# A change to a kernel

A Trainium2 kernel in Tile for eight cores. Each change is traced through the code before it is run; then its result is given, and at the end why.

## The inputs

From the reference program:

~~~python
D_MODEL = 1024
BATCH = 1
SEQ = 512
DEPTH = 1
CHUNK = 64
EPS = 1e-6
A_HEADS = 8
A_KV_HEADS = 2
A_HEAD_DIM = 64
A_GROUP = A_HEADS // A_KV_HEADS
A_WINDOW = 128
A_WINDOW_CHUNKS = A_WINDOW // CHUNK
REL_BUCKETS = 32
REL_MAX_DIST = 128
B_HEADS = 4
B_KEY_DIM = 128
B_VAL_DIM = 128
B_CONV = 4
B_CONV_CH = 2 * B_HEADS * B_KEY_DIM + B_HEADS * B_VAL_DIM
MEM_LEN = 256
X_HEADS = 4
X_HEAD_DIM = 128
N_GROUPS = 4
EXPERTS_PER_GROUP = 8
N_EXPERTS = N_GROUPS * EXPERTS_PER_GROUP
TOP_K_IN_GROUP = 2
D_EXPERT = 256
IN_SIZES = (A_HEADS * A_HEAD_DIM, A_KV_HEADS * A_HEAD_DIM, A_KV_HEADS * A_HEAD_DIM,
            B_HEADS * B_KEY_DIM, B_HEADS * B_KEY_DIM, B_HEADS * B_VAL_DIM, B_HEADS * B_VAL_DIM,
            B_HEADS, B_HEADS, D_MODEL, D_MODEL)
IN_COLS = sum(IN_SIZES)
kernel_name = "hybrid_swa_gdn_hmoe_block"
~~~

The reference program's inputs, by name, type and shape, before any split over the cores:

~~~text
x: bfloat16 [1, 512, 1024]
mem: bfloat16 [1, 256, 1024]
rel_bias_table: bfloat16 [32, 8]
norm_mix_g: bfloat16 [1, 1024]
w_in: bfloat16 [1, 1024, 4872]
a_sink: bfloat16 [1, 8]
b_conv_w: bfloat16 [1, 4, 1536]
b_A_log: bfloat16 [1, 4]
b_dt_bias: bfloat16 [1, 4]
b_norm_g: bfloat16 [1, 128]
w_up_a: bfloat16 [1, 512, 1024]
w_up_b: bfloat16 [1, 512, 1024]
w_out: bfloat16 [1, 1024, 1024]
norm_x_g: bfloat16 [1, 1024]
norm_mem_g: bfloat16 [1, 1024]
w_cq: bfloat16 [1, 1024, 512]
w_ck: bfloat16 [1, 1024, 512]
w_cv: bfloat16 [1, 1024, 512]
w_co: bfloat16 [1, 512, 1024]
norm_ffn_g: bfloat16 [1, 1024]
w_group_router: bfloat16 [1, 1024, 4]
b_group_router: bfloat16 [1, 4]
w_expert_router: bfloat16 [1, 1024, 32]
b_expert_router: bfloat16 [1, 32]
w_exp_gate: bfloat16 [1, 32, 1024, 256]
w_exp_up: bfloat16 [1, 32, 1024, 256]
w_exp_down: bfloat16 [1, 32, 256, 1024]
norm_final_g: bfloat16 [1024]
~~~

## The kernel

This version passes the check below. Parts that the changes do not touch are left out, as marked.

~~~python
import numpy as np
import ml_dtypes
import concourse.bass as bass
from concourse import mybir
BF = mybir.dt.bfloat16
F32 = mybir.dt.float32
AF = mybir.ActivationFunctionType
ALU = mybir.AluOpType
AX = mybir.AxisListType
ALLC = ("core_a", "core_b", "hbm")
GROUPS = [list(range(8))]
NEG = -30000.0
def input_shard_spec():
    return {
        "rel_bias_table": (None, ALLC),
        "a_sink": (None, ALLC),
        "b_A_log": (None, ("core_a", "core_b")),
        "b_dt_bias": (None, ("core_a", "core_b")),
        "w_ck": (None, None, ALLC),
        "w_cv": (None, None, ALLC),
        "w_exp_gate": (None, ALLC, None, None),
        "w_exp_up": (None, ALLC, None, None),
        "w_exp_down": (None, ALLC, None, None),
    }
_THR = [1, 2, 3, 4, 5, 6, 7, 8, 12, 16, 23, 32, 46, 64, 91]
def _bucket(rel):
    n = abs(rel)
    return (16 if rel > 0 else 0) + sum(n >= t for t in _THR)
def _consts():
    i = np.arange(128)
    r, c = i[:, None], i[None, :]
    same = (r // 64) == (c // 64)
    mats = {}
    mats["ident"] = np.eye(128)
    mats["ones"] = np.ones((128, 128))
    mats["U1"] = same & (r <= c)
    mats["SEL"] = same & (r > c)
    ch = np.zeros((128, 2))
    ch[:64, 0] = 1
    ch[64:, 1] = 1
    mats["CH"] = ch
    mats["MS"] = np.where(same & (r > c), 0.0, NEG)
    mats["MIT"] = np.where(same & (r <= c), 0.0, NEG)
    mats["D16"] = (r // 16) == (c // 16)
    mats["B32T"] = ((r // 32) == (c // 32)) & (r // 16 % 2 == 0) & (c // 16 % 2 == 1)
    mats["B64T"] = same & (r // 32 % 2 == 0) & (c // 32 % 2 == 1)
    mats["J"] = np.eye(128)[::-1]
    q = 127 - r
    j = np.arange(256)[None, :]
    kc = (j - 128) // 64
    qc = q // 64
    valid = (kc == qc) | (kc == qc - 1)
    mats["MR"] = np.where(valid, 0.0, NEG)
    oh = np.zeros((128, 384))
    for t in range(383):
        oh[_bucket(t - 255), t] = 1.0
    mats["OH"] = oh
    mats["FOLD"] = (r % 64) == (c % 64)
    mats["TRI"] = (r % 64) < (c % 64)
    mats["IOTA"] = np.tile(np.arange(1, 65)[None, :], (128, 1))
    offs, cols, o = {}, [], 0
    for k, m in mats.items():
        m = np.asarray(m, dtype=np.float32)
        offs[k] = (o, m.shape[1])
        cols.append(m)
        o += m.shape[1]
    return np.concatenate(cols, axis=1).astype(ml_dtypes.bfloat16), offs
def kernel(tc, ins, outs):
    import contextlib
    nc = tc.nc
    V, S, T, P, Y = nc.vector, nc.scalar, nc.tensor, nc.gpsimd, nc.sync
    out = outs[0]
    cnp, coff = _consts()
    cdram = nc.inline_tensor(cnp, name="k_consts")
    pid = nc.sync.partition_id()
    ppid = nc.gpsimd.partition_id()
    ds = bass.ds
    with contextlib.ExitStack() as st:
        pool = st.enter_context(tc.sbuf_pool(name="main", bufs=1))
        work = st.enter_context(tc.sbuf_pool(name="work", bufs=2))
        psum = st.enter_context(tc.psum_pool(name="ps", bufs=4))
        dram = st.enter_context(tc.tile_pool(name="dr", bufs=1, space=bass.MemoryType.DRAM))
        mst = st.enter_context(contextlib.ExitStack())
        cur = [mst.enter_context(tc.sbuf_pool(name="mix", bufs=1))]
        lvp = mst.enter_context(tc.sbuf_pool(name="lvp", bufs=12))
        tmp = mst.enter_context(tc.sbuf_pool(name="tmp", bufs=3))
        SH = {"x0": "s0", "AT": "s0", "x1": "s1", "GLI": "s1", "x2t": "s2", "R": "s2", "x3t": "s3", "kdz": "s3"}
        def tl(shape, dt=BF, name=None):
            return cur[0].tile(shape, dt, name=name, **({"tag": SH[name]} if name in SH else {}))
        def pl(shape, dt=BF, name=None, tag=None):
            return pool.tile(shape, dt, name=name, **({"tag": tag} if tag else {}))
        cnt = [0]
        def ps(shape=(128, 512), dt=F32, tag="a"):
            cnt[0] += 1
            return psum.tile(list(shape), dt, name=f"ps{cnt[0]}", tag=tag, bufs={"a": 4, "b": 2, "c": 2}[tag])
        def bc(ap, shape):
            return ap.to_broadcast(shape)
        x = ins["x"][0]
        xt = [tl([128, 1024], name=n) for n in ("x0", "x1", "x2t", "x3t")]
        cst = pl([128, cnp.shape[1]], name="cst")
        n1 = coff["MS"][0]
        rows = pl([64, 128], name="rows")
        V.memset(rows[:], 0.0)
        Y.dma_start(out=xt[0][:], in_=x[0:128, :])
        S.dma_start(out=cst[:, 0:n1], in_=cdram[:, 0:n1])
        for t in range(1, 4):
            Y.dma_start(out=xt[t][:], in_=x[t * 128:(t + 1) * 128, :])
        P.dma_start(out=rows[0:8, :], in_=ins["norm_mix_g"][0, :].rearrange("(a b) -> a b", b=128))
        phb = ppid // 2
        cw_ = ins["b_conv_w"][0]
        for j in range(3):
            P.dma_start(out=rows[40 + 4 * j:44 + 4 * j, :], in_=cw_[:, ds(phb * 128 + 512 * j, 128)])
        scl = tl([128, 4], name="scl")
        P.dma_start(out=scl[:, 1:2], in_=ins["b_A_log"][0, :].partition_broadcast(128))
        P.dma_start(out=scl[:, 2:3], in_=ins["b_dt_bias"][0, :].partition_broadcast(128))
        S.dma_start(out=cst[:, n1:], in_=cdram[:, n1:])
        def C(n, lo=0, hi=None):
            o, w = coff[n]
            hi = w if hi is None else hi
            return cst[:, o + lo:o + hi]
        ident = C("ident")
        hb = pid // 2
        win = ins["w_in"][0].rearrange("(k p) n -> p k n", p=128)
        wtm = tl([128, 8, 66], name="wtm")
        wk = tl([128, 8, 128], name="wk")
        wq = tl([128, 8, 128], name="wq")
        wv = tl([128, 8, 128], name="wv")
        wz = tl([128, 8, 128], name="wz")
        wsq = tl([128, 8, 64], name="wsq")
        wsk = tl([128, 8, 64], name="wsk")
        wg = tl([128, 8, 2, 128], name="wg")
        Y.dma_start(out=wtm[:, :, 64:65], in_=win[:, :, ds(hb + 2816, 1)])
        Y.dma_start(out=wtm[:, :, 65:66], in_=win[:, :, ds(hb + 2820, 1)])
        Y.dma_start(out=wtm[:, :, 0:64], in_=win[:, :, ds((pid // 4) * 64 + 640, 64)])
        Y.dma_start(out=wk[:], in_=win[:, :, ds(hb * 128 + 1280, 128)])
        Y.dma_start(out=wq[:], in_=win[:, :, ds(hb * 128 + 768, 128)])
        Y.dma_start(out=wv[:], in_=win[:, :, ds(hb * 128 + 1792, 128)])
# ... lines 138 to 143 left out
        P.dma_start(out=tabl[:], in_=ins["rel_bias_table"][:, :])
        P.dma_start(out=scl[:, 0:1], in_=ins["a_sink"][0, :].partition_broadcast(128))
        for i, n in ((1, "norm_x_g"), (2, "norm_mem_g"), (3, "norm_ffn_g")):
            P.dma_start(out=rows[i * 8:(i + 1) * 8, :], in_=ins[n][0, :].rearrange("(a b) -> a b", b=128))
        P.dma_start(out=rows[32:40, :], in_=ins["norm_final_g"][:].rearrange("(a b) -> a b", b=128))
        P.dma_start(out=rows[52:53, :], in_=ins["b_norm_g"][:, :])
# ... lines 150 to 179 left out
        for e in range(4):
            Y.dma_start(out=weg[:, e], in_=ins["w_exp_gate"][0, e].rearrange("(k p) n -> p k n", p=128))
        def const(val, name, p=128):
            t_ = pl([p, 1], F32, name=name)
            V.memset(t_[:], val)
            return t_
# ... lines 186 to 192 left out
        for i in range(14):
            T.matmul(pw[:], wz0[:, 0:128], wz0[:], start=True, stop=True)
        def gains(lo, hi, name):
            pt = ps([128, 64], BF, tag="b")
            T.transpose(pt[:], rows[:], ident[0:64, 0:64])
            c_ = pl([128, 64], F32, name=name)
            V.tensor_copy(c_[:, lo:hi], pt[:, lo:hi])
            return c_
# ... lines 201 to 204 left out
        def newton_rsqrt(dst, xv, n, scale, add, nm):
            v = work.tile([128, 8], F32, name="nv" + nm, tag="nv")
            V.tensor_scalar(v[:, 0:n], xv, scale, add, ALU.mult, ALU.add)
            y = work.tile([128, 8], F32, name="ny" + nm, tag="ny")
            t_ = work.tile([128, 8], F32, name="nt" + nm, tag="nt")
# ... lines 210 to 212 left out
            for it in range(3):
                V.tensor_tensor(t_[:, 0:n], y[:, 0:n], y[:, 0:n], ALU.mult)
                V.scalar_tensor_tensor(t_[:, 0:n], t_[:, 0:n], -0.5, v[:, 0:n], ALU.mult, ALU.mult)
                V.scalar_tensor_tensor(y[:, 0:n] if it < 2 else dst, t_[:, 0:n], 1.5, y[:, 0:n], ALU.add, ALU.mult)
            return v
        cg = gains(0, 8, "cg")
        def hnorm(src, t, dst, rs, g, tag):
            h = work.tile([128, 1024], BF, name="h", tag="h")
            V.tensor_scalar(h[:], src[:], rs, None, ALU.mult)
            pp = ps([128, 8, 128], BF, tag=tag)
            for k in range(8):
                T.transpose(pp[:, k, :], h[:, k * 128:(k + 1) * 128], ident)
            V.tensor_tensor(dst, pp[:], bc(g.unsqueeze(2), [128, 8, 128]), ALU.mult)
        def ssq(src, col, eng):
            junk = work.tile([128, 1024], BF, name="junk", tag="junk")
            if eng == "S":
                S.activation(junk[:], src[:], AF.Square, accum_out=ssx[:, col:col + 1])
            else:
                V.tensor_tensor_reduce(junk[:], src[:], src[:], 1.0, 0.0, ALU.mult, ALU.add, ssx[:, col:col + 1])
        for t in range(4):
            ssq(xt[t], t, "S" if t != 1 else "V")
            lnv = work.tile([128, 1], F32, name="lnv")
            S.activation(lnv[:], ssx[:, t:t + 1], AF.Ln, bias=eps[:], scale=1.0 / 1024)
# ... lines 236 to 241 left out
        for j in (1, 0, 2):
            P.tensor_tensor(dcv[:, j], bc(ident.unsqueeze(1), [128, 4, 128]),
                            bc(cols[:, 40 + 4 * j:44 + 4 * j].unsqueeze(2), [128, 4, 128]), ALU.mult)
        eA = tl([128, 1], F32, name="eA")
        S.activation(eA[:], scf[:, 1:2], AF.Exp)
        neA = tl([128, 1], F32, name="neA")
        V.tensor_scalar(neA[:], eA[:], -1.0, None, ALU.mult)
        def proj(w, tag, m=128):
            p_ = ps([m, 512], tag=tag)
            for k in range(8):
                T.matmul(p_[:], w(k), hT[:, k, :], start=(k == 0), stop=(k == 7))
            return p_
# ... lines 254 to 259 left out
        mab = tl([128, 4], F32, name="mab")
        V.tensor_single_scalar(mab[:], xa[:], 0.0, ALU.max)
        nab = tl([128, 4], F32, name="nab")
        V.scalar_tensor_tensor(nab[:], mab[:], -2.0, xa[:], ALU.mult, ALU.add)
# ... lines 264 to 266 left out
        NS = mybir.DependencyInfo(mybir.DependencyClass.NoSync, mybir.DependencyReason.DATA)
        def after(i, j):
            tc.add_manual_dep(i.ins, j.ins.name, NS, reason="act table order")
            return i
# ... lines 271 to 280 left out
        for nm, w, ci in (("k", wk, 1), ("q", wq, 0), ("v", wv, 2)):
# ... lines 282 to 284 left out
            if nm == "q":
                V.tensor_copy(raw[:, 4:516], p_[:])
            else:
                S.copy(raw[:, 4:516], p_[:])
            pc = ps(tag="a")
            for i in range(4):
                T.matmul(pc[:], dcv[:, ci, i, :], raw[:, 1 + i:513 + i], start=(i == 0), stop=(i == 3))
            th = tmp.tile([128, 512], BF, name=f"th{nm}", tag="t")
# ... lines 293 to 297 left out
        GU = tl([128, 4, 128], name="GU")
        GS = tl([128, 4, 128], name="GS")
# ... lines 300 to 312 left out
        pD = ps([128, 4, 128], tag="c")
        T.matmul(pD[:], C("U1"), GS[:], start=True, stop=False)
        T.matmul(pD[:], ident, bc(C("MS").unsqueeze(1), [128, 4, 128]), start=False, stop=True)
        dec = tl([128, 4, 128], name="dec")
        after(S.activation(dec[:], pD[:], AF.Exp), tblA)
        pDT = ps([128, 4, 128], tag="c")
        T.matmul(pDT[:], C("SEL"), GU[:], start=True, stop=False)
        T.matmul(pDT[:], ident, bc(C("MIT").unsqueeze(1), [128, 4, 128]), start=False, stop=True)
        decT = tl([128, 4, 128], name="decT")
        after(S.activation(decT[:], pDT[:], AF.Exp), tblA)
# ... lines 323 to 326 left out
        sqk = tmp.tile([128, 512], BF, name="sqk", tag="t")
# ... lines 328 to 350 left out
        for t in range(4):
            T.transpose(pLT[:, t, :], Lf[:, t, :], ident)
        def bm(n):
            return bc(C(n).unsqueeze(1), [128, 4, 128])
        N1 = tl([128, 4, 128], name="N1")
        V.tensor_tensor(N1[:], Lf[:], bm("D16"), ALU.mult)
        N1T = tl([128, 4, 128], name="N1T")
        V.tensor_tensor(N1T[:], pLT[:], bm("D16"), ALU.mult)
        def mm4(l, r):
            p_ = ps([128, 4, 128])
            for t in range(4):
                T.matmul(p_[:, t, :], l[:, t, :], r[:, t, :], start=True, stop=True)
            return p_
        def lv(nm):
            return lvp.tile([128, 4, 128], BF, name=nm, tag="lv")
        def evac(p_, nm, eng):
            d = lv(nm)
            if eng == "S":
                S.copy(d[:], p_[:])
            else:
                V.tensor_copy(d[:], p_[:])
            return d
        def evadd(p_, a, nm):
            d = lv(nm)
            V.tensor_tensor(d[:], p_[:], a[:], ALU.add)
            return d
# ... lines 377 to 379 left out
        N2T = evac(mm4(N1, N1T), "N2T", "V")
        P.tensor_tensor(X1[:], N1[:], bm("ident"), ALU.add)
        P.tensor_tensor(Y1[:], N1T[:], bm("ident"), ALU.add)
        LTs = tl([128, 4, 128], name="LTs")
        S.copy(LTs[:], pLT[:])
        N4 = evac(mm4(N2T, N2), "N4", "S")
        N4T = evac(mm4(N2, N2T), "N4T", "S")
# ... lines 387 to 411 left out
        GLI = tl([128, 8, 128], name="GLI")
        P.tensor_tensor(GLI[:], bc(ident.unsqueeze(1), [128, 8, 128]), bc(gcols[:, 8:16].unsqueeze(2), [128, 8, 128]), ALU.mult)
        R = tl([128, 4, 256], name="R")
        kdz = tl([128, 4, 2, 128], name="kdz")
        pk = ps([128, 4, 128], BF, tag="c")
        for t in range(4):
            T.transpose(pk[:, t, :], kT[:, t * 128:(t + 1) * 128], ident)
        pv = ps([128, 4, 128], BF, tag="c")
        for t in range(4):
            T.transpose(pv[:, t, :], vT[:, t * 128:(t + 1) * 128], ident)
        ktm = tl([128, 4, 128], name="ktm")
        S.copy(ktm[:], pk[:])
        vtm = tl([128, 4, 128], name="vtm")
        S.copy(vtm[:], pv[:])
        P.tensor_tensor(R[:, :, 0:128], vtm[:], bc(crv[:].unsqueeze(2), [128, 4, 128]), ALU.mult)
        P.tensor_tensor(R[:, :, 128:256], ktm[:], bc(crk[:].unsqueeze(2), [128, 4, 128]), ALU.mult)
        for j in range(2):
            P.tensor_tensor(kdz[:, :, j, :], ktm[:], bc(kds[:, :, j:j + 1], [128, 4, 128]), ALU.mult)
        qg = tl([128, 512], name="qg")
        P.tensor_tensor(qg[:], qT[:], gamB[:], ALU.mult)
# ... lines 432 to 441 left out
        p_ = proj(lambda k: wsq[:, k, :], "b", 64)
        aq = tl([64, 512], name="aq")
        S.activation(aq[:], p_[:], AF.Copy, scale=0.125)
        p_ = proj(lambda k: wsk[:, k, :], "b", 64)
# ... lines 446 to 451 left out
        bdr = dram.tile([1, 384], BF, name="bdr")
# ... lines 453 to 457 left out
        p_ = proj(lambda k: wz[:, k, :], "b")
        thz = tmp.tile([128, 512], BF, name="thz", tag="t")
        after(S.activation(thz[:], p_[:], AF.Tanh, scale=0.5), tblA)
        zz = tmp.tile([128, 512], BF, name="zz", tag="t")
# ... lines 462 to 468 left out
        for g in range(2):
            p_ = proj(lambda k: wg[:, k, g, :], "b")
            tg = tmp.tile([128, 512], BF, name="tg", tag="t")
# ... lines 472 to 483 left out
        PT_ = tl([128, 4, 2, 128], name="PT_")
        pya = ps([64, 512], tag="b")
        pes = tl([128, 4, 256], name="pes")
        for hf in range(2):
            p_ = ps([128, 2, 256], tag="c")
            for i in range(2):
                t = 2 * hf + i
                lo = 128 if t == 0 else 0
                T.matmul(p_[:, i, lo:], C("J"), rev[:, lo:], start=True, stop=False)
                T.matmul(p_[:, i, lo:], aq[:, t * 128:(t + 1) * 128], ak[:, t * 128 - 128 + lo:(t + 1) * 128], start=False, stop=True)
                V.reduce_max(mx[:, t:t + 1], p_[:, i, lo:], axis=AX.X)
            hs = slice(2 * hf, 2 * hf + 2)
            V.tensor_scalar(nmx[:, hs], mx[:, hs], scf[:, 0:1], -1.0, ALU.max, ALU.mult)
            for i in range(2):
                t = 2 * hf + i
                lo = 128 if t == 0 else 0
                after(S.activation(pes[:, t, lo:], p_[:, i, lo:], AF.Exp, bias=nmx[:, t:t + 1], accum_out=sm[:, t:t + 1]), tblA)
        V.tensor_scalar(es[:], nmx[:], scf[:, 0:1], None, ALU.add)
# ... lines 502 to 504 left out
        for t in range(4):
            lo = 128 if t == 0 else 0
            V.tensor_scalar(pes[:, t, lo:], pes[:, t, lo:], sm[:, t:t + 1], None, ALU.mult)
            i0 = 1 if t == 0 else 0
            ptp = ps([128, 2, 128], BF, tag="c")
            for i in range(i0, 2):
                T.transpose(ptp[:, i, :], pes[:, t, i * 128:(i + 1) * 128], ident)
            S.copy(PT_[:, t, i0:, :], ptp[:, i0:, :])
            for i in range(i0, 2):
                T.matmul(pya[:, t * 128:(t + 1) * 128], av[:, t - 1 + i, :], PT_[:, t, i, :], start=(i == i0), stop=(i == 1))
        senda = tl([64, 512], name="senda")
        S.copy(senda[:], pya[:])
        recva = pl([64, 8, 64], name="recva")
        with tc.collective(replica_groups=GROUPS, shared_outs=[recva[:]], sems=1) as cc:
# ... lines 519 to 531 left out
        AT = tl([128, 8, 128], name="AT")
        for hf in range(2):
            p_ = ps([128, 2, 256])
            for i in range(2):
                t = hf * 2 + i
                T.matmul(p_[:, i, :], wn[:, t, :], kdz[:, t].rearrange("p a b -> p (a b)"), start=True, stop=False)
                T.matmul(p_[:, i, :], ident, GLI[:, 2 * t:2 * t + 2, :].rearrange("p a b -> p (a b)"), start=False, stop=True)
            (S.copy if hf == 0 else V.tensor_copy)(AT[:, hf * 4:hf * 4 + 4, :].rearrange("p a b -> p (a b)"),
                                                   p_[:].rearrange("p a b -> p (a b)"))
        CT = tl([128, 4, 128], name="CT")
        p_ = ps([128, 4, 128])
        for t in range(4):
            T.matmul(p_[:, t, :], wn[:, t, :], aqkT[:, t, :], start=True, stop=False)
            T.matmul(p_[:, t, :], ident, qg[:, t * 128:(t + 1) * 128], start=False, stop=True)
        S.copy(CT[:], p_[:])
        Sn = [None]
        for n in range(7):
            p_ = ps([128, 128], tag="a")
            t, j = n // 2, n % 2
            T.matmul(p_[:], kdz[:, t, j, :], u0[:, t, :], start=True, stop=(n == 0))
            if n > 0:
                T.matmul(p_[:], AT[:, n, :], Sn[n][:], start=False, stop=True)
            s_ = tl([128, 128], name=f"S{n + 1}")
            V.tensor_copy(s_[:], p_[:])
# ... lines 556 to 561 left out
        for hf in range(2):
            cs_ = slice(hf * 256, hf * 256 + 256)
            po = ps([128, 256], tag="c")
            for tt in range(2):
                t = hf * 2 + tt
                T.matmul(po[:, tt * 128:(tt + 1) * 128], u0[:, t, :], aqkT[:, t, :], start=True, stop=False, skip_group_check=True)
                for j in range(2):
                    n = 2 * t + j
                    if n > 0:
                        T.matmul(po[:, (2 * tt + j) * 64:(2 * tt + j + 1) * 64], Sn[n][:], CT[:, t, j * 64:(j + 1) * 64], start=False, stop=True, skip_group_check=True)
            osq = tmp.tile([128, 256], BF, name="osq", tag="t")
            S.activation(osq[:], po[:], AF.Square)
            pn = ps([128, 256], tag="b")
            T.matmul(pn[:], C("ones"), sqq[:, cs_], start=True, stop=False)
            T.matmul(pn[:], C("ones"), osq[:], start=False, stop=True)
            lno = tmp.tile([128, 256], F32, name="lno", tag="t4")
            after(S.activation(lno[:], pn[:], AF.Ln, bias=epso[:], scale=1.0 / 128), tblB)
            ro = tmp.tile([128, 256], BF, name="ro", tag="t")
            after(S.activation(ro[:], lno[:], AF.Exp, scale=-0.5), tblB)
            oz = tmp.tile([128, 256], BF, name="oz", tag="t")
            V.tensor_tensor(oz[:], po[:], zg[:, cs_], ALU.mult)
            V.tensor_tensor(sendb[:, cs_], oz[:], ro[:], ALU.mult)
        with tc.collective(replica_groups=GROUPS, shared_outs=[recvb[:]], sems=1) as cc:
            inc = cc.remote_dma_broadcast_einops(recvb[:], sendb[:], remote_sem=cc.sems[0], rearrange="R p (S t) -> S p R t")
            cc.wait_inc(cc.sems[0], inc, acquire=[recvb[:]])
        mT = tl([128, 8, 256], name="mT")
        for t in range(2):
            ssq(memt[t], 4 + t, "V")
        newton_rsqrt(rsx[:, 4:6], ssx[:, 4:6], 2, 1.0 / 1024, 1e-6, "m")
        for t in range(2):
            hnorm(memt[t], t, mT[:, :, t * 128:(t + 1) * 128], rsx[:, 4 + t:5 + t], cols[:, 16:24], "b")
        kvs = tl([64, 256], name="kvs")
        p_ = ps([64, 256], tag="b")
        for k in range(8):
            T.matmul(p_[:], wck[:, k, :], mT[:, k, :], start=(k == 0), stop=(k == 7))
        V.tensor_copy(kvs[:], p_[:])
        p_ = ps([128, 2, 64], tag="b")
        for t in range(2):
            for k in range(8):
                T.matmul(p_[:, t, :], mT[:, k, t * 128:(t + 1) * 128], wcv[:, k, :], start=(k == 0), stop=(k == 7))
        vvs = tl([128, 2, 64], name="vvs")
        V.tensor_copy(vvs[:], p_[:])
        kg = dram.tile([8, 64, 256], BF, name="kg")
        vrec = pl([128, 2, 8, 64], name="vrec")
        with tc.collective(replica_groups=GROUPS, shared_outs=[kg[:], vrec[:]], sems=2) as cc:
            i1 = cc.remote_dma_broadcast_einops(kg[:], kvs[:], remote_sem=cc.sems[0], repeat="R p f -> S R p f")
            i2 = cc.remote_dma_broadcast_einops(vrec[:], vvs[:], remote_sem=cc.sems[1], repeat="R p i f -> S p i R f")
            cc.wait_inc(cc.sems[0], i1, acquire=[kg[:]])
            cc.wait_inc(cc.sems[1], i2, acquire=[vrec[:]])
        KT = pl([128, 4, 256], name="KT")
        P.dma_start(out=KT[:], in_=kg[:].rearrange("(h r) p f -> (r p) h f", r=2))
        xTo = pl([128, 8, 64], name="xTo")
        p_ = ps([128, 4, 128], BF, tag="b")
        for i in range(4):
            T.transpose(p_[:, i, :], xo[:, i * 128:(i + 1) * 128], ident)
        V.tensor_copy(xTo[:].rearrange("p (h i) t -> p i h t", h=2), p_[:].rearrange("p i (h t) -> p i h t", h=2))
        wrf = pl([128, 8, 36], F32, name="wrf")
        V.tensor_tensor(wrf[:], wr[:], bc(cols[:, 24:32].unsqueeze(2), [128, 8, 36]), ALU.mult)
        pA = ps([128, 8, 64], tag="b")
        for m in range(8):
            for r in range(8):
                T.matmul(pA[:, m, :], wupa[:, r, m * 128:(m + 1) * 128], recva[:, r, :], start=(r == 0), stop=(r == 7))
        ma = pl([128, 8, 64], name="ma")
        V.tensor_tensor(ma[:], pA[:], recvG[:, 0], ALU.mult)
        xoP = pl([128, 512], name="xoP")
        P.tensor_copy(xoP[:], xo[:])
        mst.close()
        cur[0] = st.enter_context(tc.sbuf_pool(name="late", bufs=1, reuse_waits="tile"))
        weu = tl([128, 4, 8, 256], name="weu")
        wed = tl([128, 4, 2, 1024], name="wed")
        for e in range(4):
            Y.dma_start(out=weu[:, e], in_=ins["w_exp_up"][0, e].rearrange("(k p) n -> p k n", p=128))
        for e in range(4):
            Y.dma_start(out=wed[:, e], in_=ins["w_exp_down"][0, e].rearrange("(k p) n -> p k n", p=128))
        mg = tl([128, 8, 64], name="mg")
        mb = tl([128, 8, 64], name="mb")
        for hf in range(2):
            ms = slice(hf * 4, hf * 4 + 4)
            pB = ps([128, 4, 64], tag="a")
            for m in range(4):
                for h in range(4):
                    T.matmul(pB[:, m, :], wupb[:, h, (hf * 4 + m) * 128:(hf * 4 + m + 1) * 128], recvb[:, 2 * h, :], start=(h == 0), stop=(h == 3))
            V.tensor_tensor(mb[:, ms], pB[:], recvG[:, 1, ms], ALU.mult)
            V.tensor_tensor(mg[:, ms], mb[:, ms], ma[:, ms], ALU.add)
        x1 = tl([128, 8, 64], F32, name="x1")
        p_ = ps([128, 8, 64], tag="a")
        for m in range(8):
            for k in range(8):
                T.matmul(p_[:, m, :], wout[:, k, m * 128:(m + 1) * 128], mg[:, k, :], start=(k == 0), stop=(k == 7))
        V.tensor_tensor(x1[:], p_[:], xTo[:], ALU.add)
        sq = tl([128, 8, 64], name="sq1")
        S.activation(sq[:], x1[:], AF.Square)
        xg = tl([128, 8, 64], name="xg1")
        V.tensor_tensor(xg[:], x1[:], bc(cols[:, 8:16].unsqueeze(2), [128, 8, 64]), ALU.mult)
        pn = ps([128, 64], tag="b")
        for k in range(8):
            T.matmul(pn[:], C("ones"), sq[:, k, :], start=(k == 0), stop=(k == 7))
        ln1 = tl([128, 64], F32, name="ln1")
        after(S.activation(ln1[:], pn[:], AF.Ln, bias=epsc[:], scale=128.0 / 1024), tblB)
        rs1 = tl([128, 64], F32, name="rs1")
        after(S.activation(rs1[:], ln1[:], AF.Exp, scale=-0.5), tblB)
        p_ = ps([128, 4, 64], tag="a")
        for m in range(4):
            for k in range(8):
                T.matmul(p_[:, m, :], wcq[:, k, m * 128:(m + 1) * 128], xg[:, k, :], start=(k == 0), stop=(k == 7))
        cq = tl([128, 4, 64], name="cq")
        V.tensor_tensor(cq[:], p_[:], bc(rs1[:].unsqueeze(1), [128, 4, 64]), ALU.mult)
        px = ps([128, 512], tag="c")
        T.matmul(px[:], ident, xoP[:], start=True, stop=False, skip_group_check=True)
        psc = ps([128, 2, 256], tag="a")
        for h in range(4):
            T.matmul(psc[(h // 2) * 64:(h // 2) * 64 + 64, h % 2, :], cq[:, h, :], KT[:, h, :], start=True, stop=True)
        for h in range(2):
            for k in range(8):
                T.matmul(px[h * 64:(h + 1) * 64, :], mg[:, k, :], wout[:, k, h * 512:(h + 1) * 512], start=False, stop=False, skip_group_check=True)
        cm = tl([128, 2], F32, name="cm")
        V.tensor_reduce(cm[:], psc[:], AX.X, ALU.max, negate=True)
        csm = tl([128, 2], F32, name="csm")
        ce = tl([128, 2, 256], name="ce")
        for h in range(2):
            after(S.activation(ce[:, h, :], psc[:, h, :], AF.Exp, bias=cm[:, h:h + 1], accum_out=csm[:, h:h + 1]), tblB)
        V.reciprocal(csm[:], csm[:])
        for h in range(2):
            V.tensor_scalar(ce[:, h, :], ce[:, h, :], csm[:, h:h + 1], None, ALU.mult)
        p_ = ps([128, 2, 2, 128], BF, tag="a")
        for h in range(2):
            for i in range(2):
                T.transpose(p_[:, h, i, :], ce[:, h, i * 128:(i + 1) * 128], ident)
        cT = tl([128, 2, 2, 128], name="cT")
        V.tensor_copy(cT[:], p_[:])
        p_ = ps([128, 4, 64], tag="a")
        for h in range(4):
            for i in range(2):
                T.matmul(p_[:, h, :], vrec[:, i, 2 * h:2 * h + 2, :].rearrange("p a b -> p (a b)"), cT[:, h % 2, i, (h // 2) * 64:(h // 2) * 64 + 64], start=(i == 0), stop=(i == 1))
        co = tl([128, 4, 64], name="co")
# ... lines 697 to 701 left out
        for h in range(2):
            for k in range(4):
                T.matmul(px[h * 64:(h + 1) * 64, :], co[:, k, :], wco[:, k, h * 512:(h + 1) * 512], start=False, stop=(k == 3), skip_group_check=True)
        x2 = tl([128, 8, 64], F32, name="x2")
        V.tensor_tensor(x2[:], p2[:], x1[:], ALU.add)
        ss2 = tl([128, 1], F32, name="ss2")
        sqj = tl([128, 512], name="sqj")
# ... lines 709 to 716 left out
        after(S.activation(rs2[:], ln2[:], AF.Exp, scale=-0.5), tblB)
        h3 = tl([128, 512], name="h3")
        V.scalar_tensor_tensor(h3[:], px[:], rs2[:], gF[:], ALU.mult, ALU.mult)
        p_ = ps([64, 36], tag="a")
        for k in range(8):
            T.matmul(p_[:], x2[:, k, :], wrf[:, k, :], start=(k == 0), stop=(k == 7))
        lg = tl([64, 36], F32, name="lg")
        V.scalar_tensor_tensor(lg[:], p_[:], rs2[0:64, :], rb[:], ALU.mult, ALU.add)
        ngm = tl([64, 1], F32, name="ngm")
        V.tensor_reduce(ngm[:], lg[:, 0:4], AX.X, ALU.max, negate=True)
        ge = tl([64, 4], F32, name="ge")
        gsum = tl([64, 1], F32, name="gsum")
        after(S.activation(ge[:], lg[:, 0:4], AF.Exp, bias=ngm[:], accum_out=gsum[:]), tblB)
        mk = tl([64, 4], F32, name="mk")
        V.tensor_scalar(mk[:], lg[:, 0:4], ngm[:], 0.0, ALU.add, ALU.is_lt)
        el = tl([64, 4, 8], F32, name="el")
        V.scalar_tensor_tensor(el[:], bc(mk[:].unsqueeze(2), [64, 4, 8]), -1e30, lg[:, 4:36].rearrange("p (a b) -> p a b", a=4), ALU.mult, ALU.add)
        elf = el[:].rearrange("p a b -> p (a b)")
        m8 = tl([64, 8], F32, name="m8")
        V.max(m8[:], elf)
        nm0 = tl([64, 1], F32, name="nm0")
        V.tensor_scalar(nm0[:], m8[:, 0:1], -1.0, None, ALU.mult)
        ex = tl([64, 32], F32, name="ex")
        after(S.activation(ex[:], elf, AF.Exp, bias=nm0[:]), tblB)
        e2 = tl([64, 1], F32, name="e2")
        lastB = after(S.activation(e2[:], m8[:, 1:2], AF.Exp, bias=nm0[:]), tblB)
        dn = tl([64, 1], F32, name="dn")
        V.scalar_tensor_tensor(dn[:], e2[:], 1.0, gsum[:], ALU.add, ALU.mult)
        V.reciprocal(dn[:], dn[:])
        sel = tl([64, 32], F32, name="sel")
        V.tensor_scalar(sel[:], elf, m8[:, 1:2], dn[:], ALU.is_ge, ALU.mult)
        cb = tl([64, 32], name="cb")
        V.tensor_tensor(cb[:], sel[:], ex[:], ALU.mult)
        tblC = after(S.preload_act_table_set("exp_and_others"), lastB)
        recv2 = tl([128, 8, 512], name="recv2")
        recvc = tl([128, 8, 4], name="recvc")
        with tc.collective(replica_groups=GROUPS, shared_outs=[recv2[:], recvc[:]], sems=2) as cc:
            i1 = cc.remote_dma_broadcast_einops(recv2[:], h3[:], remote_sem=cc.sems[0], repeat="R p f -> S p R f")
            i2 = 0
            for h in range(2):
                i2 += cc.remote_dma_broadcast_einops(recvc[h * 64:(h + 1) * 64], cb[:], remote_sem=cc.sems[1], rearrange="R p (S e) -> S p R e")
            cc.wait_inc(cc.sems[0], i1, acquire=[recv2[:]])
            cc.wait_inc(cc.sems[1], i2, acquire=[recvc[:]])
        mask = tl([128, 8, 4], name="mask")
        V.tensor_single_scalar(mask[:], recvc[:], 0.0, ALU.is_gt)
        pp = ps([128, 9, 4], tag="b")
        T.matmul(pp[:, 0:8, :], C("TRI")[0:64, :], mask[0:64], start=True, stop=False, skip_group_check=True)
        for r in range(8):
            T.matmul(pp[:, r + 1:, :], C("ones")[0:64, :], bc(mask[0:64, r:r + 1, :], [64, 8 - r, 4]), start=False, stop=(r == 7), skip_group_check=True)
        pos = tl([128, 8, 4], name="pos")
        V.scalar_tensor_tensor(pos[:], pp[:, 0:8, :], 1.0, mask[:], ALU.add, ALU.mult)
        posf = tl([128, 8, 4], F32, name="posf")
        most = tl([128, 1], I32, name="most")
        Pm = tl([128, 8, 4, 64], name="Pm")
        GT = tl([128, 8, 256], name="GT")
        cws = tl([128, 2], F32, name="cws")
        PTT = tl([128, 2, 512], name="PTT")
        Yb = tl([128, 2, 1024], name="Yb")
        hid = tl([128, 4, 2, 64], name="hid")
        the = [tl([128, 2, 128], name=f"the{j}") for j in range(2)]
        a1 = [tl([128, 2, 128], F32, name=f"a1{j}") for j in range(2)]
        part = tl([128, 8, 512], name="part")
        recv3 = tl([128, 8, 8, 64], name="recv3")
        tanhC = []
        def experts(first):
            for r in range(8):
                V.tensor_tensor(Pm[:, r], bc(C("IOTA").unsqueeze(1), [128, 4, 64]), bc(pos[:, r].unsqueeze(2), [128, 4, 64]), ALU.is_equal)
            if first:
                V.scalar_tensor_tensor(posf[:], pp[:, 0:8, :], 1.0, mask[:], ALU.add, ALU.mult)
                V.tensor_reduce(most[:], pp[:, 8, :], AX.X, ALU.max)
            pg = [ps([128, 2, 256], tag="a") for _ in range(4)]
            for r in range(8):
                for m in range(4):
                    for h in range(2):
                        hs = slice(h * 64, (h + 1) * 64)
                        T.matmul(pg[2 * h + m // 2][:, m % 2, :], recv2[hs, r, m * 128:(m + 1) * 128], Pm[hs, r].rearrange("p a b -> p (a b)"),
                                 start=(r == 0 and m % 2 == 0), stop=(r == 7), skip_group_check=True)
            for i in range(4):
                (S.copy if i % 2 == 0 else V.tensor_copy)(GT[:, 2 * i:2 * i + 2, :], pg[i][:])
            pcw = ps([128, 2, 4], tag="b")
            for j in range(2):
                for r in range(8):
                    T.matmul(pcw[:, j, :], Pm[0:64, r, 2 * j:2 * j + 2, :].rearrange("p a b -> p (a b)"), recvc[0:64, r, :], start=(r == 0), stop=(r == 7))
            pcf = pcw[:].rearrange("p a b -> p (a b)")
            V.tensor_scalar(cws[0:64, :], pcf[0:64, 0:7:6], 0.5, None, ALU.mult)
            V.tensor_scalar(cws[64:128, :], pcf[64:128, 1:8:6], 0.5, None, ALU.mult)
            ptt = ps([128, 2, 512], BF, tag="c")
            for j in range(2):
                for r in range(8):
                    T.transpose(ptt[:, j, r * 64:(r + 1) * 64], Pm[0:64, r, 2 * j:2 * j + 2, :].rearrange("p a b -> p (a b)"), ident[0:64, 0:64])
            S.copy(PTT[:], ptt[:])
            for j in range(2):
                pe_ = ps([128, 2, 4, 64], tag="b")
                for e2_ in range(2):
                    e = 2 * j + e2_
                    for m in range(4):
                        w = weg if m < 2 else weu
                        for k in range(8):
                            T.matmul(pe_[:, e2_, m, :], w[:, e, k, (m % 2) * 128:(m % 2 + 1) * 128], GT[:, k, e * 64:(e + 1) * 64], start=(k == 0), stop=(k == 7))
                gv = pe_[:, :, 0:2, :].rearrange("p e m s -> p e (m s)")
                uv = pe_[:, :, 2:4, :].rearrange("p e m s -> p e (m s)")
                th_i = S.activation(the[j][:], gv, AF.Tanh, scale=0.5)
                if first:
                    tanhC.append(after(th_i, tblC))
                V.scalar_tensor_tensor(a1[j][:], the[j][:], 1.0, gv, ALU.add, ALU.mult)
                V.tensor_tensor(hid[:, 2 * j:2 * j + 2].rearrange("p e m s -> p e (m s)"), a1[j][:], uv, ALU.mult)
                for c in range(2):
                    py = ps([128, 512], tag="a")
                    for e2_ in range(2):
                        e = 2 * j + e2_
                        for f in range(2):
                            T.matmul(py[e2_ * 64:(e2_ + 1) * 64, :], hid[:, e, f, :], wed[:, e, f, c * 512:(c + 1) * 512], start=(f == 0), stop=(f == 1), skip_group_check=True)
                    if c == 0:
                        S.activation(Yb[:, j, c * 512:(c + 1) * 512], py[:], AF.Copy, scale=cws[:, j:j + 1])
                    else:
                        V.tensor_scalar(Yb[:, j, c * 512:(c + 1) * 512], py[:], cws[:, j:j + 1], None, ALU.mult)
            for m in range(8):
                p_ = ps([128, 512], tag="a")
                for j in range(2):
                    T.matmul(p_[:], Yb[:, j, m * 128:(m + 1) * 128], PTT[:, j, :], start=(j == 0), stop=(j == 1))
                if not first:
                    V.tensor_tensor(part[:, m, :], p_[:], part[:, m, :], ALU.add)
                else:
                    (S.copy if m % 2 == 0 else V.tensor_copy)(part[:, m, :], p_[:])
        experts(True)
        nmost = nc.values_load(most[0:1, 0:1], min_val=0, max_val=512)
        with tc.If(nmost > 64):
            with tc.For_i(0, (nmost - 1) // 64):
                V.tensor_scalar(posf[:], posf[:], -64.0, None, ALU.add)
                V.tensor_copy(pos[:], posf[:])
                experts(False)
        tblD = S.preload_act_table_set("natural_log_exp_and_others")
        with tc.collective(replica_groups=GROUPS, shared_outs=[recv3[:]], sems=1) as cc:
            tot = 0
            for m in range(8):
                tot += cc.remote_dma_broadcast_einops(recv3[:, :, m, :], part[:, m, :], remote_sem=cc.sems[0], rearrange="R p (S t) -> S p R t")
            cc.wait_inc(cc.sems[0], tot, acquire=[recv3[:]])
        p_ = ps([128, 8, 64], tag="c")
        for r in range(8):
            T.matmul(p_[:], ident, recv3[:, r], start=(r == 0), stop=(r == 7))
        x3 = tl([128, 8, 64], F32, name="x3")
        V.tensor_tensor(x3[:], p_[:], x2[:], ALU.add)
        sq3 = tl([128, 8, 64], name="sq3")
        S.activation(sq3[:], x3[:], AF.Square)
        xg3 = tl([128, 8, 64], F32, name="xg3")
        V.tensor_tensor(xg3[:], x3[:], bc(cols[:, 32:40].unsqueeze(2), [128, 8, 64]), ALU.mult)
        pn = ps([128, 64], tag="b")
        for k in range(8):
            T.matmul(pn[:], C("ones"), sq3[:, k, :], start=(k == 0), stop=(k == 7))
        ln3 = tl([128, 64], F32, name="ln3")
        after(S.activation(ln3[:], pn[:], AF.Ln, bias=eps[:], scale=1.0 / 1024), tblD)
        rs3 = tl([128, 64], F32, name="rs3")
        after(S.activation(rs3[:], ln3[:], AF.Exp, scale=-0.5), tblD)
        yT = tl([128, 8, 64], name="yT")
        V.tensor_tensor(yT[:], xg3[:], bc(rs3[:].unsqueeze(1), [128, 8, 64]), ALU.mult)
        pt = ps([128, 512], BF, tag="c")
        for k in range(8):
            h = k // 4
            T.transpose(pt[h * 64:(h + 1) * 64, (k % 4) * 128:(k % 4 + 1) * 128], yT[:, k, :], ident)
        yo = tl([128, 512], name="yo")
        V.tensor_copy(yo[:], pt[:])
        recv4 = tl([128, 8, 512], name="recv4")
        with tc.collective(replica_groups=GROUPS, shared_outs=[recv4[:]], sems=1) as cc:
            inc = cc.remote_dma_broadcast_einops(recv4[:], yo[:], remote_sem=cc.sems[0], repeat="R p f -> S p R f")
            cc.wait_inc(cc.sems[0], inc, acquire=[recv4[:]])
        for h in range(2):
            (Y if h == 0 else S).dma_start(out=out[0].rearrange("(r p) (h f) -> h p r f", p=64, h=2)[h], in_=recv4[h * 64:(h + 1) * 64])
~~~

## The check

Each version is built for the chip and then run in the instruction-level simulator with its race detector on. The run must end, and the outputs must be finite and agree with the reference within bounds. A version can fail by a data race, a semaphore race, a deadlock, NaN or inf, wrong values, a read of memory that it has not written, or a refusal by the build. The simulator fills memory that was never written with NaN and refuses most reads of bytes that still belong to an earlier tile. Tile gives a tile its slot at its first write; tiles of one tag take their slots in the order in which the code first writes them, while other ready work may be reordered; a deadlock over slots is found when the kernel is built.

## Change 1, to the kernel above

~~~diff
--- before.py
+++ after.py
@@ -84,7 +84,8 @@
         cur = [mst.enter_context(tc.sbuf_pool(name="mix", bufs=1))]
         lvp = mst.enter_context(tc.sbuf_pool(name="lvp", bufs=12))
         tmp = mst.enter_context(tc.sbuf_pool(name="tmp", bufs=3))
-        SH = {"x0": "s0", "AT": "s0", "x1": "s1", "GLI": "s1", "x2t": "s2", "R": "s2", "x3t": "s3", "kdz": "s3"}
+        SH = {"x0": "s0", "AT": "s0", "x1": "s1", "GLI": "s1", "x2t": "s2", "R": "s2", "x3t": "s3", "kdz": "s3",
+              "xa1": "v0", "x3": "v0", "sq1": "v1", "sq3": "v1", "xg1": "v2", "yT": "v2", "h3": "v3", "yo": "v3"}
         def tl(shape, dt=BF, name=None):
             return cur[0].tile(shape, dt, name=name, **({"tag": SH[name]} if name in SH else {}))
         def pl(shape, dt=BF, name=None, tag=None):
@@ -627,6 +628,8 @@
         P.tensor_copy(xoP[:], xo[:])
         mst.close()
         cur[0] = st.enter_context(tc.sbuf_pool(name="late", bufs=1, reuse_waits="tile"))
+        xtra = tl([128, 8, 512], name="xtra")
+        P.memset(xtra[:], 0.0)
         weu = tl([128, 4, 8, 256], name="weu")
         wed = tl([128, 4, 2, 1024], name="wed")
         for e in range(4):
@@ -643,7 +646,7 @@
                     T.matmul(pB[:, m, :], wupb[:, h, (hf * 4 + m) * 128:(hf * 4 + m + 1) * 128], recvb[:, 2 * h, :], start=(h == 0), stop=(h == 3))
             V.tensor_tensor(mb[:, ms], pB[:], recvG[:, 1, ms], ALU.mult)
             V.tensor_tensor(mg[:, ms], mb[:, ms], ma[:, ms], ALU.add)
-        x1 = tl([128, 8, 64], F32, name="x1")
+        x1 = tl([128, 8, 64], F32, name="xa1")
         p_ = ps([128, 8, 64], tag="a")
         for m in range(8):
             for k in range(8):
@@ -764,7 +767,7 @@
         for r in range(8):
             T.matmul(pp[:, r + 1:, :], C("ones")[0:64, :], bc(mask[0:64, r:r + 1, :], [64, 8 - r, 4]), start=False, stop=(r == 7), skip_group_check=True)
         pos = tl([128, 8, 4], name="pos")
-        V.scalar_tensor_tensor(pos[:], pp[:, 0:8, :], 1.0, mask[:], ALU.add, ALU.mult)
+        V.scalar_tensor_tensor(pos[:], pp[:, 0:8, :], 41.0, mask[:], ALU.add, ALU.mult)
         posf = tl([128, 8, 4], F32, name="posf")
         most = tl([128, 1], I32, name="most")
         Pm = tl([128, 8, 4, 64], name="Pm")
@@ -778,12 +781,12 @@
         part = tl([128, 8, 512], name="part")
         recv3 = tl([128, 8, 8, 64], name="recv3")
         tanhC = []
-        def experts(first):
+        pos2 = tl([128, 8, 4], name="pos2")
+        Pm2 = part[:, :, 0:256].rearrange("p r (e s) -> p r e s", e=4)
+        def slots(Pm, pos):
             for r in range(8):
                 V.tensor_tensor(Pm[:, r], bc(C("IOTA").unsqueeze(1), [128, 4, 64]), bc(pos[:, r].unsqueeze(2), [128, 4, 64]), ALU.is_equal)
-            if first:
-                V.scalar_tensor_tensor(posf[:], pp[:, 0:8, :], 1.0, mask[:], ALU.add, ALU.mult)
-                V.tensor_reduce(most[:], pp[:, 8, :], AX.X, ALU.max)
+        def experts(first, Pm):
             pg = [ps([128, 2, 256], tag="a") for _ in range(4)]
             for r in range(8):
                 for m in range(4):
@@ -832,19 +835,27 @@
                         V.tensor_scalar(Yb[:, j, c * 512:(c + 1) * 512], py[:], cws[:, j:j + 1], None, ALU.mult)
             for m in range(8):
                 p_ = ps([128, 512], tag="a")
+                onS = first and m % 3 == 2
                 for j in range(2):
-                    T.matmul(p_[:], Yb[:, j, m * 128:(m + 1) * 128], PTT[:, j, :], start=(j == 0), stop=(j == 1))
-                if not first:
-                    V.tensor_tensor(part[:, m, :], p_[:], part[:, m, :], ALU.add)
+                    T.matmul(p_[:], Yb[:, j, m * 128:(m + 1) * 128], PTT[:, j, :], start=(j == 0), stop=(j == 1 and not onS))
+                if onS:
+                    T.matmul(p_[:], ident, xtra[:, m, :], start=False, stop=True)
+                    S.copy(part[:, m, :], p_[:])
                 else:
-                    (S.copy if m % 2 == 0 else V.tensor_copy)(part[:, m, :], p_[:])
-        experts(True)
+                    V.tensor_tensor((part if first else xtra)[:, m, :], p_[:], xtra[:, m, :], ALU.add)
+        mo_ = tl([128, 1], F32, name="mo_")
+        V.tensor_reduce(mo_[:], pp[:, 8, :], AX.X, ALU.max)
+        V.tensor_scalar(most[:], mo_[:], 40.0, None, ALU.add)
+        slots(Pm, pos)
+        V.scalar_tensor_tensor(posf[:], pp[:, 0:8, :], 41.0, mask[:], ALU.add, ALU.mult)
         nmost = nc.values_load(most[0:1, 0:1], min_val=0, max_val=512)
         with tc.If(nmost > 64):
             with tc.For_i(0, (nmost - 1) // 64):
                 V.tensor_scalar(posf[:], posf[:], -64.0, None, ALU.add)
-                V.tensor_copy(pos[:], posf[:])
-                experts(False)
+                V.tensor_copy(pos2[:], posf[:])
+                slots(Pm2, pos2)
+                experts(False, Pm2)
+        experts(True, Pm)
         tblD = S.preload_act_table_set("natural_log_exp_and_others")
         with tc.collective(replica_groups=GROUPS, shared_outs=[recv3[:]], sems=1) as cc:
             tot = 0
~~~

### Trace

1. Hunks in order.
 - SH gains tags v0 (xa1, x3), v1 (sq1, sq3), v2 (xg1, yT), v3 (h3, yo), all in pool `late`, bufs=1.
 - `xtra` [128,8,512] bf16, 8 KiB per partition, is the first tile of `late`, zeroed by GpSimd.
 - The late `x1` is renamed `xa1`.
 - `pos` adds 41 where it added 1.
 - `pos2` is new, `Pm2` is a view of `part`, `slots` is split out, and `experts` takes `Pm`.
 - The final projection adds `xtra`: on PE for m=2 and 5 of the first pass, otherwise on VectorE. `mo_` feeds `most`. The overflow loop now stands before `experts(True, Pm)`.

2. Do the shared tags collide in lifetime? `xa1` and `x3` are both F32 [128,8,64], 2 KiB. `xa1` is last read, in the printed lines, by `V.tensor_tensor(x2[:], p2[:], x1[:], ALU.add)`. `x3` is written after `recv3` arrives and depends on `x2`. `sq1` is read by the ones matmul into `pn` and `xg1` by the `wcq` matmul, both ahead of `cq`; `sq3` and `yT` depend on that chain through `x2`. In each pair the first writes occur in code order and the earlier holder's release waits on nothing that needs the later writer. No slot cycle.

3. `h3` and `yo` need more care, because `h3` is the source of a remote DMA. Could `yo` overwrite it before the outgoing read ends? `yo` depends on `recv3` from all eight cores. Each core sends its `part` only after using `recv2`, acquired by `cc.wait_inc(cc.sems[0], i1, acquire=[recv2[:]])`, which includes this core's `h3`. Every copy has therefore landed before `yo` is written. Closed by the data chain.

4. Does the rename matter? The old late `x1` picked up tag s1; now `xa1` takes v0. The mix tiles named `x1` and `GLI` keep s1 in the other pool. The Python variable stays `x1`, so its readers are unchanged.

5. Space: `xtra` adds 8192 B, plus `pos2` (64 B of data) and `mo_` (4 B) with padding. Sharing removes 2048 + 1024 + 1024 + 1024 = 5120 B. Growth is a little over 3 KiB. The total cannot be formed because allocations are left out.

6. `xtra`'s bytes belonged to `mix` tiles. `P.memset(xtra[:], 0.0)` is its first write, and the pool has `reuse_waits="tile"`, so it waits for those tiles. Their readers precede `mst.close()`, and none depends on a later GpSimd instruction. GpSimd writing SBUF is legal; all 4096 elements per partition are written before any read.

7. Positions, by hand. `pp[:, 0:8]` is the exclusive prefix count, so the first selected token gets 41 and the 24th gets 64. The 25th gets 65. Unselected tokens get 0 from the mask. With IOTA 1..64, the first pass takes positions 41 to 64 and leaves slots 1 to 40 empty: zero gathered columns, zero weights, zero rows out. Does bf16 `pos` lose anything? Integers through 256 are exact, and rounded larger values never come down to 64. `posf` is F32 and exact.

8. Trip count. `pp[:, 8, :]` is the total per expert; `most` is its maximum plus 40.
 - Count 24: nmost=64, the If is skipped, all 24 tokens are in the first pass.
 - Count 25: nmost=65, 64//64 = 1 trip, position 65 becomes 1.
 - Count 60: nmost=100, 99//64 = 1 trip, positions 65..100 become 1..36.
 - Count 100: nmost=140, 139//64 = 2 trips; the second maps 129..140 to 1..12.
 Each selected token is matched exactly once: after a subtraction, earlier positions are at most 0. `max_val=512` would be exceeded only above a count of 472. Two choices per token over 32 experts average 512·2/32 = 32, so that would need extreme routing.

9. Is `mo_` legal? `V.tensor_reduce` reads one PSUM tensor and writes F32 SBUF; `tensor_scalar` then converts 40 + count to I32. Counts are small and exact. `pp` is fully consumed by `pos`, `mo_` and `posf` before the If, so the loop's tag "b" allocations can reuse its bank.

10. Does `Pm2` alias something live? It covers columns 0..255 of each of the eight 512-column rows of `part`. In `experts(False, Pm2)` the output goes to `xtra`, never `part`, so the one-hot survives its gather, weight and transpose reads. The next trip's `slots(Pm2, pos2)` rewrites it after those reads, across the loop's back edge. `experts(True, Pm)` reads the separate `Pm`, written before the If and untouched by the loop. It writes `part` at its end. The strides are 512 for r, 64 for e and 1 for s, so `(a b)` merges to 256 contiguous elements. Closed.

11. Final projection. First pass, m=0: two matmuls, stop on j=1, VectorE writes p_ + xtra to `part`. m=2: j=1 has stop=False, then `T.matmul(p_[:], ident, xtra[:, m, :], start=False, stop=True)` adds 512 columns in the same 2 KiB bank, and `S.copy` evacuates. m=5 is the same; m=7 is VectorE. All eight rows of `part` are written. In a loop trip `onS` is False and `xtra` is updated in place at identical indices. Each VectorE add has one PSUM input, which the Trainium skill's PSUM page allows. Sums are rounded through bf16, as the old accumulation was.

12. First writes moved into a conditional: `GT`, `cws`, `PTT`, `Yb`, `hid`, `the`, `a1` and `part` are now first written inside If/For_i. If the branch is skipped, is any read before being written? `experts(True)` rewrites each fully: `GT` by four pairs, `cws` in both halves, `Yb` for both c and both j. No stale value is needed. Waits first met in the skipped branch must be kept for the other path; that is Tile's bookkeeping and stays a residual risk.

13. Activation tables: `tblC` now stands before the If while the ordered Tanh is after it, and `tblD` shares the final block with those Tanh instructions with no printed edge between them. Can Tanh meet the wrong set? The Trainium skill's ScalarE page says that a missing function gives wrong values silently, but that the compiler back end puts a load before every activation needing one. The order then costs time rather than values. The cross-block NoSync edge is another builder risk.

14. Weighing: slot coverage, aliasing and accumulation all close. The riskiest new access is `Pm2` inside `part`, closed by loop trips writing `xtra` instead. What remains is builder treatment of tiles first written in a conditional, the cross-block ordering edge, and the unseen space total. The forecast is a pass.

Verdict before the run: it passes the check (chance of passing: 66 in 100).

### Result

The version passed the check.

## Why change 1 passed

A near version deadlocked:

~~~text
concourse.bass_interp.DeadlockException: Deadlock detected!
Tile ps94_1597 (needed by I-1483, BassTileLoopBlock from kernel.py::851) is waiting for a slot of tag 'b' of pool 'ps' (bufs=2); only 1 of that tag's slots is held (by ps89_1430), but this control-flow block can't start until as many are free as its body uses.
If the tiles on a line above must be live at the same time, raise bufs= for their tag or give some of them another tag.
Core 0, ins I-1826, InstTensorScalarPtr from kernel.py::856 deadlocked waiting for instruction I-1520, InstTensorTensor from kernel.py::786 to complete in instruction I-1826
[cut]
~~~

From that version to this one:

~~~diff
--- before.py
+++ after.py
@@ -782,8 +782,10 @@
         recv3 = tl([128, 8, 8, 64], name="recv3")
         tanhC = []
-        def slots():
+        pos2 = tl([128, 8, 4], name="pos2")
+        Pm2 = part[:, :, 0:256].rearrange("p r (e s) -> p r e s", e=4)
+        def slots(Pm, pos):
             for r in range(8):
                 V.tensor_tensor(Pm[:, r], bc(C("IOTA").unsqueeze(1), [128, 4, 64]), bc(pos[:, r].unsqueeze(2), [128, 4, 64]), ALU.is_equal)
-        def experts(first):
+        def experts(first, Pm):
             pg = [ps([128, 2, 256], tag="a") for _ in range(4)]
             for r in range(8):
@@ -845,16 +847,14 @@
         V.tensor_reduce(mo_[:], pp[:, 8, :], AX.X, ALU.max)
         V.tensor_scalar(most[:], mo_[:], 40.0, None, ALU.add)
-        slots()
+        slots(Pm, pos)
+        V.scalar_tensor_tensor(posf[:], pp[:, 0:8, :], 41.0, mask[:], ALU.add, ALU.mult)
         nmost = nc.values_load(most[0:1, 0:1], min_val=0, max_val=512)
         with tc.If(nmost > 64):
-            V.scalar_tensor_tensor(posf[:], pp[:, 0:8, :], 41.0, mask[:], ALU.add, ALU.mult)
             with tc.For_i(0, (nmost - 1) // 64):
                 V.tensor_scalar(posf[:], posf[:], -64.0, None, ALU.add)
-                V.tensor_copy(pos[:], posf[:])
-                slots()
-                experts(False)
-            V.scalar_tensor_tensor(pos[:], pp[:, 0:8, :], 41.0, mask[:], ALU.add, ALU.mult)
-            slots()
-        experts(True)
+                V.tensor_copy(pos2[:], posf[:])
+                slots(Pm2, pos2)
+                experts(False, Pm2)
+        experts(True, Pm)
         tblD = S.preload_act_table_set("natural_log_exp_and_others")
         with tc.collective(replica_groups=GROUPS, shared_outs=[recv3[:]], sems=1) as cc:
~~~

The riskiest place is PSUM tag "b", which has two slots, across the overflow loop. The rule comes from the message: a control-flow block "can't start until as many are free as its body uses". The body of `experts` takes `pcw` and then two `pe_` tiles from that tag.

The counter in `ps` names the tiles. If `ps94` is `pcw`, the four `pg` tiles are ps90 to ps93 and `ps89` is `pp`. The message prints no variable, but `pp` is the last tag "b" tile written before the loop, and `pcw`, the first in its body, comes five calls of `ps` later, as 94 comes after 89.

In the near version `V.scalar_tensor_tensor(pos[:], pp[:, 0:8, :], 41.0, ...)` stood after `For_i`, inside the `If`, to restore the `pos` that the loop had overwritten. It kept `pp` live past the loop, so the loop waited for the slot of `pp`. That last read is I-1826: the message puts it at line 856, which by the hunk header `-845,16` is this line, and the loop at line 851. It waited for I-1520, the `slots` instruction of line 786 in the loop, to finish with `pos`. That closes the cycle.

The passing version removes the need for a restore. The loop writes `pos2` and `Pm2`, so `Pm` survives for `experts(True, Pm)`, which does not read `pos`. `posf` is computed before the `If`, so the last read of `pp` precedes the loop and both "b" slots can come free. `Pm2` can lie in `part` because loop trips accumulate into `xtra`.

The trace in hindsight. The forecast was right. Step 9 decided it: `pp` is consumed "by `pos`, `mo_` and `posf` before the If", which is what frees its tag "b" slot. Step 10 gave the other half, that `Pm` needs no restoring. The trace did not state the rule that, as the message puts it, a control-flow block "can't start until as many are free as its body uses".

Step 5's space sum and step 6's "none depends on a later GpSimd instruction" rested on left-out lines. The run settles both doubts for the build, along with step 12's tiles first written under a conditional. Step 13's activation table order on a chip was not run.

To carry over. When a loop or conditional takes PSUM tiles from a small tag, find every tile of that tag written before the block and check that its last read also comes before the block. A value restored after a loop by rereading such a tile can close a slot cycle, which separate copies for the loop avoid.
